# A change to a kernel

A Trainium2 kernel in raw Bass. Each change is traced through the code before it is run; then its result is given, and at the end why.

## The inputs

From the reference program:

~~~python
D_MODEL = 1024
BATCH = 1
SEQ = 256
DEPTH = 2
HEAD_DIM = 64
N_SB_HEADS = 12
SB_WIDTH = N_SB_HEADS * HEAD_DIM
N_MEM_HEADS = 4
MEM_WIDTH = N_MEM_HEADS * HEAD_DIM
MEM_TOKENS = 256
MIX_WIDTH = SB_WIDTH + MEM_WIDTH
POOL_WINDOWS = (2, 4, 8, 16)
N_POOL_GROUPS = len(POOL_WINDOWS)
POOL_WIDTH = SB_WIDTH
POOL_GROUP = POOL_WIDTH // N_POOL_GROUPS
D_FF = -(-8 * D_MODEL // (3 * 256)) * 256
SB_BLOCK = 128
N_A_LAYERS = DEPTH // 2
N_B_LAYERS = DEPTH - N_A_LAYERS
EPS = 1e-6
DEPTH_2 = 1
PLE_DIM = 256
RMS_EPS = 1e-6
A_HEAD_DIM = 64
A_HEADS = D_MODEL // 128
A_WIDTH = A_HEADS * A_HEAD_DIM
MOBA_BLOCK = 256
MOBA_TOPK = 3
Q_CHUNK = 16
REL_BUCKETS = 32
REL_MAX_EXACT = REL_BUCKETS // 2
REL_MAX_DIST = 128
B_HEAD_DIM = 64
B_HEADS = D_MODEL // 128
B_WIDTH = B_HEADS * B_HEAD_DIM
DECAY_RANK = 64
ICLR_RANK = 64
GN_EPS = 64e-5
A_COLS = 4 * A_WIDTH
RW_COLS = 4 * B_WIDTH + DECAY_RANK + ICLR_RANK
IN_COLS = A_COLS + RW_COLS + 2 * D_MODEL
_drawn_inputs = setup_inputs
def setup_inputs(seed=0):
    out = dict(first_inputs(seed))
    for name, value in second_inputs(seed + 1).items():
        if name != "x":
            out[name + "_2"] = value
    return out
def setup_inputs(seed=0):
    import zlib
    import numpy as np
    out = dict(_drawn_inputs(seed))
    spreads = {}
    factors = {'mem_norm': 8.0,
     'b_norm_mix': 6.059,
     'k_k_2': 13.474,
     'ln_x_b_2': 4.283,
     'kv_norm': 3.185,
     'b_norm_ffn': 4.811}
    for name, (base, spread) in spreads.items():
        noise = np.random.default_rng([zlib.crc32(name.encode()), seed]).standard_normal(out[name].shape)
        drawn = base * np.exp(spread * noise) if base else spread * noise
        out[name] = __import__('jax').numpy.asarray(drawn.astype(out[name].dtype))
    for name, factor in factors.items():
        out[name] = (out[name] * factor).astype(out[name].dtype)
    return out
~~~

## The kernel

This version passes the check below. Parts that the changes do not touch are left out, as marked.

~~~python
from contextlib import ExitStack
import numpy as np
import concourse.bass as bass
from concourse import mybir
from concourse.alu_op_type import AluOpType as ALU
ACT = mybir.ActivationFunctionType
F32 = mybir.dt.float32
F32R = mybir.dt.float32r
AX_X = mybir.AxisListType.X
P = 128
D = 1024
T = 256
# ... lines 13 to 98 left out
def program(nc, io, out):
    ctx = ExitStack()
    with ctx:
# ... lines 102 to 122 left out
        ones = sb("ones", [P, P])
# ... lines 124 to 141 left out
        before = sb("before", [P, 2 * P], F32, block1)
# ... lines 143 to 223 left out
        ps = [ctx.enter_context(nc.psum_tensor(f"ps{i}", [P, 512], F32)) for i in range(6)]
        both = ctx.enter_context(nc.psum_tensor("ps67", [P, 2, 512], F32))
        ps += [both[:, 0, :], both[:, 1, :]]
        PROJ, STAT, LOG, TRA, OUTP = ps[0:2], ps[2], ps[3:5], ps[5], ps[6:8]
# ... lines 228 to 238 left out
        sq_done, stat_done, rv_done, rs_done = sem("sq_done"), sem("stat_done"), sem("rv_done"), sem("rs_done")
# ... lines 240 to 387 left out
        def _(sp):
# ... lines 389 to 427 left out
        def _(pe):
# ... lines 429 to 434 left out
            def product(dst, wh, wl, xh, xl, first, last):
                nc.tensor.matmul(dst, wh, xh, start=first, stop=False, skip_group_check=True)
                nc.tensor.matmul(dst, wh, xl, start=False, stop=False, skip_group_check=True)
                return nc.tensor.matmul(dst, wl, xh, start=False, stop=last, skip_group_check=True)
# ... lines 439 to 450 left out
            def tokens(u, s, g, gp, rh, rl, k0=0, between=None):
# ... lines 452 to 454 left out
                for i in range(2):
                    if between is not None and i == 1:
                        between()
                    for k in range(KD):
# ... lines 459 to 461 left out
                        nc.tensor.matmul(dst, xh, wh, start=(i == 0 and k == 0), stop=False, skip_group_check=True)
                        nc.tensor.matmul(dst, xh, wl, start=False, stop=False, skip_group_check=True)
                        last = nc.tensor.matmul(dst, xl, wh, start=False, stop=(k == KD - 1), skip_group_check=True)
# ... lines 465 to 475 left out
            def stats_both():
                pe.wait_ge(sq_done, 32)
                pe.wait_ge(rv_done, 5)
                nc.tensor.matmul(STAT[:, 0:T], ones[:, :], ACC[:, 1, :], start=True, stop=True, skip_group_check=True)
                for i in range(2):
                    last = nc.tensor.matmul(STAT[:, T + i:T + i + 1], ACC[:, 1, i * P:(i + 1) * P], ones[:, 0:1],
                                            start=False, stop=True, skip_group_check=True)
                last.then_inc(stat_done, 1)
            def stats(n, cols):
                if n == 6:
                    pe.wait_ge(plain_done, 1)
                    pe.wait_ge(rv_done, 6)
                    nc.tensor.matmul(STAT[:, 0:T], ones[:, :], ACC[:, 0, :], start=True, stop=True,
                                     skip_group_check=True).then_inc(stat_done, 1)
                    return
                need(pe, rv_done, n)
                if n < 2:
                    pe.wait_ge(sums_done, n + 1)
                    last = nc.tensor.matmul(STAT[:, 0:T], ones[:, :], ACC[:, n, :], start=True, stop=True,
                                            skip_group_check=True)
                    if n == 0:
                        for i in range(2):
                            last = nc.tensor.matmul(STAT[:, T + i:T + i + 1], ACC[:, 0, i * P:(i + 1) * P], ones[:, 0:1],
                                                    start=False, stop=True, skip_group_check=True)
# ... lines 500 to 502 left out
                nc.tensor.matmul(STAT[:, 0:T], ones[:, :], ACC[:, 0, :], start=True, stop=False, skip_group_check=True)
                last = nc.tensor.matmul(STAT[:, 0:T], ones[:, :], ACC[:, 1, :], start=False, stop=True, skip_group_check=True)
                if n == 7:
                    pe.wait_ge(y_sq, 4)
                    for m in (6, 7):
                        last = nc.tensor.matmul(STAT[:, 0:T], ones[:, :], SGT[:, m, :], start=False, stop=(m == 7),
                                                skip_group_check=True)
                if cols:
                    for i in range(2):
                        for b in range(2):
                            last = nc.tensor.matmul(STAT[:, T + i:T + i + 1], ACC[:, b, i * P:(i + 1) * P], ones[:, 0:1],
                                                    start=False, stop=(b == 1), skip_group_check=True)
# ... lines 515 to 539 left out
            def half(u, n):
# ... lines 541 to 544 left out
                if u in V_UNITS:
                    for k in range(KD):
# ... lines 547 to 550 left out
                        nc.tensor.matmul(dst, xh, wh, start=(n == 0 and k == 0), stop=False, skip_group_check=True)
                        nc.tensor.matmul(dst, xh, wl, start=False, stop=False, skip_group_check=True)
                        last = nc.tensor.matmul(dst, xl, wh, start=False, stop=(k == KD - 1), skip_group_check=True)
# ... lines 554 to 621 left out
            def logits(g):
                Q, K, _, _ = operands(g)
# ... lines 624 to 627 left out
                for i in range(2):
                    last = nc.tensor.matmul(LOG[g % 2][:, i * T:(i + 1) * T], Q[:, i * P:(i + 1) * P], K,
                                            start=(i == 0), stop=True, skip_group_check=True)
# ... lines 631 to 639 left out
            def pv(g):
                _, _, values, q = operands(g)
                pe.wait_ge(att_copied, g + 1)
                bank = OUTP[(g // 2) % 2]
                need(pe, att_out, g // 2 - 1)
                for sj in range(2):
                    last = nc.tensor.matmul(bank[q:q + HALF, 0:T], values(sj), PTS[:, g % 2, sj, :],
                                            start=(sj == 0), stop=(sj == 1), skip_group_check=True)
                last.then_inc(att_pv, 1)
            def grouped(b):
                if b == 0:
                    pe.wait_ge(group_in, 16)
                pe.wait_ge(pooled_done, (2, 3, 3)[b])
                src = {0: SA, 1: SB, 2: SA, 3: SB}
                def piece(bank, col, p0, p1, g, d0, d1):
                    for n in range(2):
                        last = nc.tensor.matmul(bank[p0:p1, col:col + T], WG[:, 2 * g + n, d0:d1],
                                                src[g][:, 3 * g // 2 + n, 16:16 + T], start=(n == 0 and col == 0),
                                                stop=(n == 1), skip_group_check=True)
                    return last
                if b < 2:
                    pe.wait_ge(att_exp, 3 + b)
                else:
                    pe.wait_ge(att_out, 1)
                bank = (LOG[0], LOG[1], OUTP[0])[b]
                for half in range(2):
                    t = 2 * b + half
                    col = half * T
                    g = (2 * t) // 3
                    if t % 3 == 0:
                        last = piece(bank, col, 0, P, g, 0, P)
                    elif t % 3 == 1:
                        piece(bank, col, 0, HALF, g, P, 192)
                        last = piece(bank, col, HALF, P, g + 1, 0, HALF)
                    else:
                        last = piece(bank, col, 0, P, g, HALF, 192)
                last.then_inc(grouped_done, 1)
            def blogits(g):
                Q, K, _, _ = operands(g)
                pe.wait_ge(evac_done, first_group(M_UNITS[0]) + 1)
                pe.wait_ge(rv_done, 4)
                pe.wait_ge(att_exp, g)
                for i in range(2):
                    last = nc.tensor.matmul(STAT[:, i * T:(i + 1) * T], Q[:, i * P:(i + 1) * P], K,
                                            start=(i == 0), stop=True, skip_group_check=True)
                last.then_inc(att_logits, 1)
            def out_bank(pair):
                n = PAIRS.index(pair)
                need(pe, sb_out, n - 1)
                if n < 2:
                    pe.wait_ge(att_out, 2)
                return OUTP[n % 2]
            def bpv(g):
                _, _, values, q = operands(g)
                pe.wait_ge(att_copied, g + 1)
                bank = out_bank(f"m{(g - 4) // 2}")
                for sj in range(2):
                    last = nc.tensor.matmul(bank[q:q + HALF, 0:T], values(sj), PTS[:, g % 2, sj, :],
                                            start=(sj == 0), stop=(sj == 1), skip_group_check=True)
                last.then_inc(att_pv, 1)
            def sbz(h):
                q = HALF * (h % 2)
                pe.wait_ge(evac_done, first_group(max(Q_UNITS[h // 4], K_UNITS[h // 4])) + 1)
                need(pe, sb_arg, h - 1)
                if h < 2:
                    pe.wait_ge(grouped_free, 3)
                Q, K = QT[q:q + HALF, h // 2, :], KT[q:q + HALF, h // 2, :]
                nc.tensor.matmul(LOG[h % 2][:, 0:P], K[:, P:T], Q[:, P:T], start=True, stop=False, skip_group_check=True)
                nc.tensor.matmul(LOG[h % 2][:, P:3 * P], K[:, 0:P], Q, start=False, stop=False,
                                 skip_group_check=True).then_inc(sb_z, 1)
            def sbcum(h):
                pe.wait_ge(sb_sp, h + 1)
                z, s = LOG[h % 2], SP[:, h % 2, :]
                nc.tensor.matmul(z[:, 0:P], ntri[:, :], s[:, 0:P], start=False, stop=False, skip_group_check=True)
                nc.tensor.matmul(z[:, P:3 * P], ntri[:, :], s[:, P:3 * P], start=False, stop=False, skip_group_check=True)
                nc.tensor.matmul(z[:, 2 * P:3 * P], nones[:, :], s[:, 0:P], start=False, stop=True,
                                 skip_group_check=True).then_inc(sb_cum, 1)
            def sbpv(h):
                q = HALF * (h % 2)
                pe.wait_ge(sb_wt, h + 1)
                pe.wait_ge(evac_done, first_group(V_UNITS[h // 4]) + 1)
                bank = out_bank(f"s{h // 2}")
                W, c = WT[:, h % 2, :], slice(h * HALF, (h + 1) * HALF)
                nc.tensor.matmul(bank[q:q + HALF, 0:T], V[:, 0, c], W[:, P:3 * P], start=True, stop=False,
# ... lines 724 to 733 stand in the diff
                last.then_inc(table_done, 1)
            fills = turns()
            def claim(b):
                need(pe, taken[b], fills[b])
                fills[b] += 1
            def holds(b):
                need(pe, taken[b], fills[b])
            def mm(dst, w, x, first=False, last=True):
                return nc.tensor.matmul(dst, w, x, start=first, stop=last, skip_group_check=True)
            def unit_rw(u):
                simple(XH, XL, 0, lambda u: from_x(32) if u == U_RW else None)(u)
            def fill(u, half):
                g = first_group(u)
                gate = U_GATE <= u < U_PA or U_QA <= u < U_VA or U_ZA <= u < U_GATE
                if gate:
                    if half == 0:
                        bank_free(g)
                    half_ready(u, half)
                    for k in range(KD):
                        c = slice((half * KD + k) * P, (half * KD + k + 1) * P)
                        last = product(PROJ[g % 2][:, half * T:(half + 1) * T], hi[:, u % 4, c], lo[:, u % 4, c],
                                       XH[:, k, :], XL[:, k, :], half == 0 and k == 0, k == KD - 1)
                elif U_VA <= u < U_ZA:
                    if half == 0:
                        bank_free(g)
                    half_ready(u, 1)
                    for k in range(KD):
                        xh, xl = (r[:, k, half * P:(half + 1) * P] for r in (XH, XL))
                        wh, wl = (w[:, u % 4, k * T:(k + 1) * T] for w in (hi, lo))
                        dst = PROJ[g % 2][:, half * T:(half + 1) * T]
                        mm(dst, xh, wh, half == 0 and k == 0, False)
                        mm(dst, xh, wl, False, False)
                        last = mm(dst, xl, wh, False, k == KD - 1)
                else:
                    if u == U_PA and half == 0:
                        pe.wait_ge(yah_ready, 4)
                        pe.wait_ge(yal_ready, 4)
                    half_ready(u, half)
                    last = rows(u, g + half, 8 * half, 4, YAH, YAL)
                    if half == 0:
                        last.then_inc(part_done, 1)
                if half == 1:
                    last.then_inc(unit_done, 1)
            def rows(u, g, n0, nk, rh, rl):
                bank_free(g)
                for m in range(2):
                    for k in range(nk):
                        c = slice((n0 + m * nk + k) * P, (n0 + m * nk + k + 1) * P)
                        last = product(PROJ[g % 2][:, m * T:(m + 1) * T], hi[:, u % 4, c], lo[:, u % 4, c],
                                       rh[:, k, :], rl[:, k, :], m == 0 and k == 0, k == nk - 1)
                return last
            def rw_first():
                unit_rw(U_RW)
                stats_both()
                unit_rw(U_RW + 1)
            def unit_lr(u):
                g = first_group(u)
                bank_free(g)
                half_ready(u, 0)
                half_ready(u, 1)
                for k in range(KD):
                    c = slice(k * P, (k + 1) * P)
                    last = product(PROJ[g % 2][:, 0:T], hi[:, u % 4, c], lo[:, u % 4, c], XH[:, k, :], XL[:, k, :],
                                   k == 0, k == KD - 1)
                last.then_inc(unit_done, 1)
            def low():
                pe.wait_ge(tanh_done, 1)
                pe.wait_ge(low_in, 16)
                for p0, banks in ((0, (LOG0, LOG1)), (HALF, (OUT0, OUT1))):
                    for n, b in enumerate(banks):
                        claim(b)
                        for j in range(2):
                            ct = 2 * n + j
                            last = mm(ps[b][:, j * T:(j + 1) * T], low_up[p0:p0 + HALF, ct * P:(ct + 1) * P],
                                      C[p0:p0 + HALF, 16, 1:], j == 0)
                        last.then_inc(filled[b], 1)
            def head_sums(src):
                for n, b in enumerate((LOG0, LOG1)):
                    claim(b)
                    for j in range(2):
# ... lines 814 to 1019 left out
                banks = (B_, A_)
                for b in banks:
                    claim(b)
                y_taken[g], b_taken[g] = fills[A_], fills[B_]
                for ctl in range(2):
                    for i in range(2):
                        for par in range(2):
                            for hh in range(2):
                                c, o = 2 * i + par, rows_of(hh)
                                col = (2 * ctl + i) * CHUNK
                                last = mm(ps[banks[par]][o, col:col + CHUNK], ST8[o, c, ctl, :],
                                          C[o, 2 * g + ctl, 1 + c * CHUNK:1 + (c + 1) * CHUNK], ctl == 0 and i == 0, False)
                last.then_inc(state_done, 1)
            def yt(g):
                banks = (B_, A_)
                pe.wait_ge(state_done, g + 1)
                for b in GRAM_BANKS[1] + GRAM_BANKS[2]:
                    holds(b)
                def local(w, x, done):
                    for q in range(4):
                        for hh in range(2):
                            for par in range(2):
                                r = rows_of(par)
                                last = mm(ps[banks[par]][rows_of(hh), q * CHUNK:(q + 1) * CHUNK], w(r, hh, q), x(r, hh, q),
                                          False, done)
                                if done and q == 3 and hh == 1:
                                    last.then_inc(filled[banks[par]], 1)
                local(lambda r, hh, q: TOK[r, 2, q, hh * HALF:(hh + 1) * HALF], lambda r, hh, q: MC[r, hh, q, :], False)
                for b in (C_, LOG1):
                    holds(b)
                local(lambda r, hh, q: SAO[r, hh, q, :], lambda r, hh, q: MB[r, hh, q, :], True)
            def gn(g):
                pe.wait_ge(taken[B_], b_taken[g])
                pe.wait_ge(taken[A_], y_taken[g])
                claim(GN)
                mm(ps[GN][:, :], heads, KK[:, 2 * g:2 * g + 2, :], True).then_inc(filled[GN], 1)
            y_taken, b_taken = {}, {}
            def gn2(g):
                pe.wait_ge(gn_sq, g + 1)
                token_sums(GN, YQ, 2)
            def gn3(g):
                pe.wait_ge(gn_rs, g + 1)
                to_channels((GN,))
            def pair_of(u0, groups, ready):
                for k0, k1 in groups:
                    for u in (u0, u0 + 1):
                        g = first_group(u)
                        for m in range(2):
                            if k0 == 0:
                                if m == 0:
                                    bank_free(g)
                                half_ready(u, m)
                            for k in range(k0, k1):
                                ready(k)
                                c = slice((m * KD + k) * P, (m * KD + k + 1) * P)
                                last = product(PROJ[g % 2][:, m * T:(m + 1) * T], hi[:, u % 4, c], lo[:, u % 4, c],
                                               XH[:, k, :], XL[:, k, :], m == 0 and k == 0, k == KD - 1)
                        if k1 == KD:
                            last.then_inc(unit_done, 1)
            def out2_first():
                pair_of(U_OUT2, ((0, 6), (6, 8)), from_x(40))
            def eup(j):
                if j == 0:
                    pe.wait_ge(pl_ready, 2)
                    pe.wait_ge(ph_ready, 2)
                half_ready(U_EUP, j // 2)
                rows(U_EUP, first_group(U_EUP) + j, 4 * j, 2, PH, PL).then_inc(part_done if j < 3 else unit_done, 1)
            def unit_pb(u):
                g = first_group(u)
                if u == U_PB:
                    pe.wait_ge(ybh_ready, 2)
                    pe.wait_ge(ybl_ready, 2)
                for half in range(2):
                    half_ready(u, half)
                    last = rows(u, g + half, 8 * half, 4, YBH, YBL)
                    if half == 0:
                        last.then_inc(part_done, 1)
                last.then_inc(unit_done, 1)
            def unit_out2(u):
                if u > U_OUT2 + 1:
# ... lines 1100 to 1105 stand in the diff
                elif u == U_EGATE + 3:
                    g = first_group(u)
                    bank_free(g)
                    for m in range(2):
                        half_ready(u, m)
                        for k in range(KD):
                            c = slice((m * KD + k) * P, (m * KD + k + 1) * P)
                            last = product(ps[(g % 2, ST)[m]][:, m * T:(m + 1) * T], hi[:, u % 4, c], lo[:, u % 4, c],
                                           XH[:, k, :], XL[:, k, :], k == 0, k == KD - 1)
                        last.then_inc(half_out if m == 0 else unit_done, 1)
            run({
                "consts": consts, "table": table_,
                "norm_mem": lambda: None,
                "unit_mk": simple(HH, HL, 8, lambda u: from_e(0) if u == 0 else None),
                "unit_mv": unit_mv,
                "stats": lambda n, c: stats(n, c),
                "unit_qm": unit_qm,
                "unit_pool": simple(XH, XL, 0, lambda u: None),
                "unit_out": unit_out,
                "gu": gu, "down": down,
                "unit_k": simple(XH, XL, 0, first_k),
                "unit_q": simple(HH, HL, 8, lambda u: None),
                "logits": logits, "turn": turn, "pv": pv, "grouped": grouped,
                "half": half, "out_part": out_part, "blogits": blogits, "bturn": turn, "bpv": bpv, "sbz": sbz, "sbcum": sbcum, "sbpv": sbpv,
                "rw_first": rw_first, "unit_rw": unit_rw, "unit_lr": unit_lr, "low": low, "kk": kk, "kk_norm": kk_norm,
                "bonus": bonus, "fill": fill, "mlog": mlog, "mturn": mturn, "mpv": mpv, "tok": tok, "grams": grams, "lv": lv,
                "level_y": level_y, "level_n": level_n, "apply": apply, "chunks": chunks, "scan": scan, "sa": sa,
                "state": state, "yt": yt, "gn": gn, "gn2": gn2, "gn3": gn3, "unit_pb": unit_pb, "unit_out2": unit_out2, "out2_first": out2_first, "eup": eup, "unit_egate": unit_egate,
            })
        @block.scalar
        def _(act):
            def split_hi(u, s, n):
                if isinstance(u, int):
                    act.wait_ge(loaded[s], 16 * (u // 4 + 1))
                else:
                    act.wait_ge(loaded[s], arrivals(u, s))
                h = n // 2 if n == UNIT else 6 * P
                nc.scalar.activation(hi[:, s, 0:h], raw[:, s, 0:h], ACT.Copy).then_inc(hi_ready, 1)
                nc.scalar.activation(hi[:, s, h:n], raw[:, s, h:n], ACT.Copy).then_inc(hi_ready, 1)
            arrivals_at = {}
            def arrivals(u, s):
                i, base = arrivals_at["now"]
                return i * 16 + 16 * ((base[s]) // 4 + 1)
            def loop_units(u0, n, body):
                if n >= 8:
                    with act.Fori(0, n // 4) as i:
                        for j in range(4):
                            ahead = u0 + j + AHEAD
                            arrivals_at["now"] = (i, {ahead % 4: ahead})
                            body(i * 4 + (u0 + j), (u0 + j) % 4)
                    n0 = n - n % 4
                else:
                    n0 = 0
                for j in range(n0, n):
                    body(u0 + j, (u0 + j) % 4)
            def arrived(u):
                return 16 * (u // 4 + 1)
            def ahead(u):
                if U_OUTA <= u < N_UNITS - AHEAD:
                    split_hi(u + AHEAD, (u + AHEAD) % 4, width(u + AHEAD))
            def split_tile(dst, src, gain, ready):
                kw = {"scale": gain} if gain is not None else {}
                nc.scalar.activation(dst, src, ACT.Copy, **kw).then_inc(ready, 1)
            def rstd(n, cols):
                act.wait_ge(rv_done, n + 1)
                last = nc.scalar.activation(RS[:, n % 2, :], RV[:, 0:T], ACT.Sqrt)
                if cols:
                    last = nc.scalar.activation(RSC[:, n % 2, :], RV[:, T:T + 2], ACT.Sqrt)
                last.then_inc(rs_done, 1)
            act.dma_start(vec[:, :], io["vec"]).then_inc(vecs_in, 16)
            def mem_in_():
                nc.scalar.preload_act_table_set("sqrt_and_others")
                h = UNIT // 2
                act.wait_ge(first_in, 16)
                nc.scalar.activation(hi[:, 0, 0:h], raw[:, 0, 0:h], ACT.Copy).then_inc(hi_ready, 1)
                act.wait_ge(vecs_in, 16)
                for k in range(KD):
                    if k % 4 == 0:
                        act.wait_ge((mem_in, mem_rest)[k // 4], 16)
                    split_tile(HH[:, 8 + k, :], MEM[:, k, :], vec[:, VEC["mem_norm"] + k:VEC["mem_norm"] + k + 1], eh_ready)
# ... lines 1186 to 1311 left out
            def bsoft(g):
                act.wait_ge(att_max, g + 1)
                need(act, att_turned, g - 1)
                for i in range(2):
                    last = nc.scalar.activation(PR[:, g % 2, i, :], STAT[:, i * T:(i + 1) * T], ACT.Exp,
# ... lines 1317 to 1579 left out
        def _(dve):
# ... lines 1581 to 1601 left out
            def rstd(n, cols, eps=EPS):
# ... lines 1603 to 1605 left out
                link(nc.vector.tensor_scalar(RV[:, 0:w], STAT[:, 0:w], 1.0 / D, eps, ALU.mult, ALU.add))
                nc.vector.reciprocal(RV[:, 0:w], RV[:, 0:w]).then_inc(rv_done, 1)
# ... lines 1608 to 1853 left out
            def blogits(g):
                dve.wait_ge(att_logits, g + 1)
                link(nc.vector.tensor_reduce(MX[:, g % 2, :], STAT[:, :].rearrange("p (a b) -> p a b", a=2), AX_X, ALU.max))
# ... lines 1857 to 1874 left out
            def sbz(h):
# ... lines 1876 to 1879 left out
                nc.vector.tensor_tensor(S[:, 0:2 * P], S[:, 0:2 * P], before[:, :], ALU.mult).then_inc(sb_sp, 1)
# ... lines 1881 to 2258 left out
        def _(pool):
# ... lines 2260 to 2264 left out
            def consts():
                nc.gpsimd.memset(ones[:, :], 1.0)
                nc.gpsimd.memset(nones[:, :], -1.0)
                nc.gpsimd.memset(before[:, :], 1.0)
                link(nc.gpsimd.memset(notbefore[:, :], 0.0))
                nc.gpsimd.affine_select(ident[:, :], ones[:, :], [[-1, P]], ALU.is_equal, 0.0, base=0, channel_multiplier=1)
                nc.gpsimd.affine_select(ntri[:, :], nones[:, :], [[-1, P]], ALU.is_ge, 0.0, base=0, channel_multiplier=1)
                nc.gpsimd.affine_select(before[:, :], before[:, :], [[0, 2], [1, P]], ALU.is_gt, 0.0, base=0,
# ... lines 2273 to 2317 left out
            def residual(n, base):
                def tiles(*_):
# ... lines 2320 to 2438 left out
~~~

## The check

Each version is built for the chip and then run in the instruction-level simulator with its race detector on. The run must end, and the outputs must be finite and agree with the reference within bounds. A version can fail by a data race, a semaphore race, a deadlock, NaN or inf, wrong values, a read of memory that it has not written, or a refusal by the build. The simulator fills memory that was never written with NaN and refuses most reads of bytes that still belong to an earlier tile. The race detector takes semaphore waits and drains, with what follows from them, as order. Queue order serves between TensorE's matmuls and transposes, except in the row-tile case below; on another engine it does not order a compute instruction's write after an earlier compute instruction's read, whatever the distance. It also counts as data races, when nothing orders them, two engines on one PSUM bank and 32-partition quadrant, reads included; two matmuls from different row tiles of one tiling mode into one bank and quadrant; and two Pool instructions in which different Q7 cores both read or both write the same 16 partitions, the cores being counted from each operand's start partition. A wait on an engine's compute instruction covers its earlier compute instructions. Most reads of SBUF or PSUM bytes last written under another tensor's name are refused, padding included.

## Change 1, to the kernel above

~~~diff
--- before.py
+++ after.py
@@ -724,10 +724,12 @@
                                  skip_group_check=True)
                 nc.tensor.matmul(bank[q:q + HALF, P:T], V[:, 1, c], W[:, 0:P], start=False, stop=True,
                                  skip_group_check=True).then_inc(sb_pv, 1)
+            def keep_busy(n):
+                for _ in range(n):
+                    nc.tensor.matmul(STAT[:, 0:T], ones[:, :], before[:, :], start=True, stop=True, skip_group_check=True)
             def consts():
                 pe.wait_ge(const_done, 1)
-                for _ in range(8):
-                    nc.tensor.matmul(STAT[:, 0:T], ones[:, :], before[:, :], start=True, stop=True, skip_group_check=True)
+                keep_busy(8)
             def table_():
                 pe.wait_ge(buckets_in, 32)
                 last = nc.tensor.matmul(LOG[0][0:8, 0:T], RB, OH, start=True, stop=True, skip_group_check=True)
@@ -1100,6 +1102,8 @@
                     simple(XH, XL, 0, lambda u: None)(u)
             def unit_egate(u):
                 if u == U_EGATE:
+                    pe.wait_ge(rv_done, 8)
+                    keep_busy(4)
                     pair_of(u, tuple((k, k + 1) for k in range(KD)), from_x(48))
                 elif u == U_EGATE + 2:
                     simple(XH, XL, 0, lambda u: None)(u)
~~~

### Trace

1. The hunks, in order.
   - Hunk 1 adds `keep_busy(n)`, which issues n matmuls into `STAT[:, 0:T]` (`ps[2]`, one bank, all four quadrants) from `ones` and `before`. `consts()` now calls `keep_busy(8)` in place of the inline loop.
   - Hunk 2, in `unit_egate` for `u == U_EGATE`, adds `pe.wait_ge(rv_done, 8)` and `keep_busy(4)` ahead of `pair_of`. It touches the STAT bank, `ones`, `before` and semaphore `rv_done`.

2. Hunk 1, `consts`. The old loop ran 8 times over the same matmul with the same arguments; the new call does the same after `pe.wait_ge(const_done, 1)`. `keep_busy` is defined just above `consts` in the same scope. The emitted stream is unchanged.

3. Operand legality at the new site. `ones` is [128,128] F32 in SBUF, `before` is [128,256] F32, and the destination is 256 fp32 columns, 1 KiB of a 2 KiB bank. These are the shapes of the passing call. `start=True` clears the bits of the whole bank.

4. Are `ones` and `before` still intact so late? `before` is allocated with `sb("before", [P, 2 * P], F32, block1)`, whereas `ones` has only `sb("ones", [P, P])`. The fourth argument names a region: `block1`. `ones` is used by every `stats` call, the late ones included. `before` has its last printed read in `sbz` on the Vector engine, `S[:, 0:2 * P] ... before[:, :]`, which belongs to the first block's heads.

5. What does `block1` mean for the bytes? The program joins two blocks: the first has DEPTH layers, and the second (`_2` inputs) has the RWKV path, with names such as `TOK`, `ST8`, `MC`, `MB`, `SAO`, `KK`, `YQ`, `low_up`. A separate allocation argument named `block1` fits a stack or scope closed when the first block is done, after which second-block tensors take the same bytes. `U_EGATE` lies in the second block: `unit_egate` is listed after `unit_out2`, `eup` and `unit_pb`, and it reads from `from_x(48)`, past `from_x(32)` for `U_RW` and `from_x(40)` for `U_OUT2`. So the new read of `before` comes after the whole second-block mixer has run.

6. The lines that would show which tensors overlie `before` are among those left out (124 to 223). What the printed lines do give is the distinction: `ones` and, at line 123, no scope; `before` with `block1`. If the region is reused, the bytes carry another tensor's name. The check states that most reads of bytes last written under another tensor's name are refused. No printed line rewrites `before` after `consts` in Pool, where `memset(before[:, :], 1.0)` and `affine_select` run once.

7. Next, the STAT bank at the new site. `rv_done` counts: `stats_both` waits 5, `stats(6)` waits 6, `stats(n)` needs n, `stats(7)` needs 7. Vector `rstd` does `reciprocal(RV...).then_inc(rv_done, 1)` after `tensor_scalar(RV, STAT)`, linked. So `rv_done >= 8` means that rstd 7 has finished with STAT. A later reader is statistics 8, if there is one, but its matmul comes after on the PE queue unless placed earlier.

8. Could the wait deadlock? The eighth increment comes from the rstd following `stats(7)`, whose matmuls wait `y_sq` of 4. In `stats`, `n == 7` exists, with `SGT[:, m, :]` added for the squares of m 6 and 7. If `stats(7)` is issued on PE after `unit_egate`, the wait would hang. The names suggest that it is the norm of the second block's output after `out2`, while the gate consumes XH built from that norm through `from_x(48)`. XH data for the gate would then follow `rs_done` after rstd 7, so `pair_of` would itself wait on what follows the eighth increment, and the new wait adds no cycle. The order list is not printed.

9. Later use of STAT: `u == U_EGATE + 3` writes `ps[(g % 2, ST)[m]]` with `start` at k 0, on the same PE queue after the dummies. TensorE matmuls start and complete in program order, as the Trainium skill's TensorE page says, so that write comes after. Its first matmul opens with `first`, so the dummies' values are overwritten.

10. Weighing. The bank use closes with the `rv_done` wait, and the fresh `start` closes leftover values. The open place is the late read of `before`, a `block1` tensor, inside the second block. With first-block storage reused, the dummy matmul reads bytes last written under another name, which would be refused on every schedule; a race with the overlaying writer is the second possibility. The forecast is a refused read of another tensor's bytes.

Verdict before the run: it reads memory that it has not written, or goes out of bounds (chance of passing: 17 in 100).

### Result

The version read memory that it had not written, or went out of bounds.

~~~text
RuntimeError: Attempt to read data for sbuf tensor before (id: 37) accessed memory that's potentially conflicting with
  - ZA (line 105, 
~~~

## Trying a fix

Steps 4 to 6 and 10 found it: the message names `before` (id: 37) and a conflict with `ZA` (line 105), then is cut. The late `keep_busy(4)` reads `before`. A repair needs a moving operand valid at both calls; `ones`, taken twice, supplies it.

~~~diff
--- before.py
+++ after.py
@@ -727,5 +727,7 @@
             def keep_busy(n):
                 for _ in range(n):
-                    nc.tensor.matmul(STAT[:, 0:T], ones[:, :], before[:, :], start=True, stop=True, skip_group_check=True)
+                    for j in range(2):
+                        nc.tensor.matmul(STAT[:, j * P:(j + 1) * P], ones[:, :], ones[:, :], start=True, stop=True,
+                                         skip_group_check=True)
             def consts():
                 pe.wait_ge(const_done, 1)
~~~

`ones` has no `block1` argument and serves every statistics product, so the late read should find its own bytes. Two products of 128 columns cover the same 256 columns of `STAT`, and nothing reads their values. The wait for `rv_done` at 8 is kept. What remains is whether that count is reached before the gate and whether an unprinted user of bank 2 still holds it; the printed order makes both unlikely to fail. Chance of passing: 85 in 100.

The patched version passed the check.

The run confirms that reading `ones` twice removes the refused read and that the kept wait for `rv_done` at 8 neither hangs nor races; the patched version was not run on a chip. The patch cures the fault. It gives up only the single 256-column product: `consts()` now issues 16 matmuls and the gate 8. The forecast's "the printed order" is false, since the order list is not printed, so that part was a guess.

## Why change 1 failed

The rule comes from the check: most reads of bytes last written under another tensor's name are refused, and this matmul's read of `before` is one of them. In the kernel before the change the same matmul stood only in `consts()`, right after `const_done`, while the bytes were still `before`'s own.

On a chip the matmul would multiply foreign bytes into a product that appears to be discarded: the PSUM page of the Trainium skill says a `start` matmul clears the bank's bits, so later sums do not add to it. Likely only the checker objects; not run.

The trace in hindsight. The decisive steps were 4 to 6. The overlap itself was inferred, as step 6 admits; the result settles it.

Step 9 is false where it says "so the dummies' values are overwritten". For m = 1 the write goes to `[:, m * T:(m + 1) * T]`, columns 256 to 511, while the dummies fill columns 0 to 255. `start` clears the bank's bits and leaves that data in place.

Steps 5 and 8 rested on names and an unprinted order list. The patched version keeps `pe.wait_ge(rv_done, 8)` and passes, so step 8's deadlock doubt is closed. The possible race with the overlaying writer, named in step 10, is absent there, since TensorE no longer reads `before` in `keep_busy`.

To carry over. When a change reuses an early helper late in a kernel, check the allocation scope of every operand it reads: a tensor allocated with a region argument such as `block1` may have lost its bytes by then, even if its name is still reachable.
